# A change to a kernel

A Trainium2 kernel in Tile for eight cores. Each change is traced through the code before it is run; then its result is given, and at the end why.

## The inputs

From the reference program:

~~~python
D_MODEL = 1024
BATCH = 1
SEQ = 256
DEPTH = 1
DEC_BATCH = 1
DEC_SEQ = 512
PAST_LEN = 128
DIFF_HEADS = 4
DIFF_HEAD_DIM = 64
DIFF_WIDTH = DIFF_HEADS * 2 * DIFF_HEAD_DIM
NA_HEADS = 8
NA_HEAD_DIM = 64
NA_WIDTH = NA_HEADS * NA_HEAD_DIM
GRID_W = 64
NA_WIN_ROWS = 8
NA_WIN_COLS = 16
NA_QCB = NA_WIN_COLS
NA_KCB = 2 * NA_WIN_COLS
NA_NCB = GRID_W // NA_QCB
GATE_WIDTH = 2 * D_MODEL
IN_SPLITS = [DIFF_WIDTH, 2 * DIFF_WIDTH, 3 * DIFF_WIDTH, 3 * DIFF_WIDTH + NA_WIDTH, 3 * DIFF_WIDTH + 2 * NA_WIDTH, 3 * DIFF_WIDTH + 3 * NA_WIDTH]
IN_WIDTH = 3 * DIFF_WIDTH + 3 * NA_WIDTH + GATE_WIDTH
T5_BUCKETS = 32
T5_MAX_DIST = 128
Q_BLOCK = 128
N_EXPERTS = 16
EXPERT_FF = 2816
CAPACITY_FACTOR = 2
EPS = 1e-6
kernel_name = "hybrid_diffattn_natten_ec_encoder"
~~~

The reference program's inputs, by name, type and shape, before any split over the cores:

~~~text
x_prompt: bfloat16 [1, 256, 1024]
x_sample: bfloat16 [1, 512, 1024]
norm1_g: bfloat16 [1, 1024]
w_in: bfloat16 [1, 1024, 5120]
diff_q_norm: bfloat16 [1, 64]
diff_k_norm: bfloat16 [1, 64]
lambda_q1: bfloat16 [1, 64]
lambda_k1: bfloat16 [1, 64]
lambda_q2: bfloat16 [1, 64]
lambda_k2: bfloat16 [1, 64]
diff_subln_g: bfloat16 [1, 128]
rel_bias: bfloat16 [32, 4]
na_q_norm: bfloat16 [1, 64]
na_k_norm: bfloat16 [1, 64]
na_rpb: bfloat16 [1, 8, 15, 31]
w_branch_diff: bfloat16 [1, 512, 1024]
w_branch_na: bfloat16 [1, 512, 1024]
w_out: bfloat16 [1, 1024, 1024]
norm2_g: bfloat16 [1, 1024]
w_router: bfloat16 [1, 1024, 16]
w_expert_gate: bfloat16 [1, 16, 1024, 2816]
w_expert_up: bfloat16 [1, 16, 1024, 2816]
w_expert_down: bfloat16 [1, 16, 2816, 1024]
~~~

## The kernel

This version passes the check below. Parts that the changes do not touch are left out, as marked.

~~~python
import numpy as np
import ml_dtypes
import concourse.bass as bass
import concourse.tile as tile
from concourse import mybir
from concourse.libnrt import ArmIdentity
from concourse.replica_groups import get_dma_mask_from_physical
F32 = mybir.dt.float32
BF = mybir.dt.bfloat16
FH = mybir.dt.float16
I32 = mybir.dt.int32
ALU = mybir.AluOpType
ACTF = mybir.ActivationFunctionType
AX = mybir.AxisListType
PSUM = bass.MemoryType.PSUM
ALLG = [list(range(8))]
NEG = -1e30
EPS = 1e-6
NCELL = 37
CELL = 4096
DEPTH = 3
def input_shard_spec():
    al = ("core_a", "core_b", "hbm")
    return {
        "rel_bias": (None, ("core_a", "core_b")),
        "na_rpb": (None, al, None, None),
        "w_expert_gate": (None, al, None, None),
        "w_expert_up": (None, al, None, None),
        "w_expert_down": (None, al, None, None),
    }
def _t5_onehot():
    rel = np.arange(-511, 512)
    n = np.abs(rel)
    nf = np.maximum(n, 1).astype(np.float32)
    lg = np.log(nf / np.float32(8)) / np.float32(np.log(16.0)) * np.float32(8)
    large = np.minimum(8 + lg.astype(np.int32), 15)
    for e, b in ((8, 8), (16, 10), (32, 12), (64, 14)):
        large[n == e] = b
    bucket = np.where(rel > 0, 16, 0) + np.where(n < 8, n, large)
    oh = np.zeros((32, 1024), np.float32)
    oh[bucket, np.arange(1023)] = 1.0
    return oh
# ... lines 43 to 52 left out
    cs = np.clip(np.arange(64) - 8, 0, 48)
# ... lines 54 to 65 left out
def kernel(tc, ins, outs):
# ... lines 67 to 98 left out
    t5_d = nc.dram_tensor("t5_d", [1024], BF)
    na_d = nc.dram_tensor("na_d", [8, 63, 8], BF)
    na4_d = nc.dram_tensor("na4_d", [4, 127, 4], BF)
    from contextlib import ExitStack
    ctx = ExitStack()
    with ctx:
        ctx.enter_context(nc.allow_low_precision(reason="16-bit operands feed the PE"))
        ctx.enter_context(nc.allow_non_contiguous_dma(reason="small vectors and head slices"))
        X = ctx.enter_context(tc.tile_pool(name="mem", bufs=1, reuse_waits="tile"))
        PS = ctx.enter_context(tc.tile_pool(name="ps", bufs=1, space=PSUM))
        uid = [0]
        def T(shape, dt, name, off):
            uid[0] += 1
            return X.tile(shape, dt, name=f"{name}_{uid[0]}", offset=off)
        def nbytes(shape, dt):
            n = 4 if dt in (F32, I32) else 2
            for s in shape[1:]:
                n *= s
            return (n + 31) // 32 * 32
        class Bump:
            def __init__(self, start, end):
                self.o, self.end = start, end
            def __call__(self, shape, dt, name):
                t = T(shape, dt, name, self.take(nbytes(shape, dt)))
                return t
            def take(self, n):
                o = self.o
                self.o += (n + 31) // 32 * 32
                assert self.o <= self.end, (self.o, self.end)
                return o
        def pa(shape, dt=F32):
            return PS.tile(shape, dt, tag="pa", name="pa", bufs=3)
        def pb(shape, dt=F32):
            return PS.tile(shape, dt, tag="pb", name="pb", bufs=2)
        def pc(shape, dt=F32):
            return PS.tile(shape, dt, tag="pc", name="pc", bufs=3)
        S = [i * CELL for i in range(NCELL)]
        F = Bump(NCELL * CELL, 208 * 1024)
# ... lines 137 to 142 left out
        corec = F([128, 4], F32, "corec")
        g1 = F([128, 8], BF, "g1")
        g1f = F([128, 3, 8], F32, "g1f")
        gq = F([128, 2], BF, "gq")
        gqf = F([128, 2], F32, "gqf")
        gsub = F([128, 1], BF, "gsub")
        gsf = F([128, 1], F32, "gsf")
        epst = F([128, 1], F32, "epst")
        nhalf = F([128, 8], F32, "nhalf")
        lsum = F([128, 2], F32, "lsum")
# ... lines 153 to 188 left out
        ]
        wraw = T([128, 8, 704], BF, "wraw", S[13])
        wv = w_in[0].rearrange("(k p) c -> p k c", p=128)
        wj = w_in[0].rearrange("(k p) (j c) -> p k j c", p=128, c=512)
        wqk = wraw[:, :, 0:256].rearrange("p k (j h c) -> p k h j c", h=2, c=64)
        t5c = T([32, 1], BF, "t5c", S[7])
        t5oh = T([32, 1024], BF, "t5oh", S[7] + 32)
# ... lines 196 to 198 left out
        lprod = T([128, 2, 64], F32, "lprod", S[7] + 3072)
        t5row = T([1, 1024], BF, "t5row", S[8])
        nar = T([127, 80], BF, "nar", S[8] + 2048)
        junk = T([128, 1024], BF, "junk", S[9])
        mask = T([128, 5, 256], BF, "mask", o_he1)
        nc.gpsimd.memset(rpb[:], 0.0)
        nc.gpsimd.memset(onesblk[:], 0.0)
        nc.gpsimd.memset(onesblk[0:64, 0:64], 1.0 / 64)
        nc.gpsimd.memset(onesblk[64:128, 64:128], 1.0 / 64)
        nc.gpsimd.memset(onesbf[:], 1.0)
        nc.gpsimd.memset(epst[:], EPS)
        nc.gpsimd.memset(nhalf[:], -0.5)
        nc.scalar.activation(lsum[:, 0:1], epst[:], ACTF.Ln)
        nc.scalar.dma_start(out=cst[:], in_=c_h[:, :])
        nc.gpsimd.dma_start(out=g1[:], in_=ins["norm1_g"][0].rearrange("(k p) -> p k", p=128))
        for t in (1, 2):
            for i in range(2):
                nc.sync.dma_start(out=xt3[t][:, i, :], in_=xsrc[t][:, :, i, :])
        nc.scalar.dma_start(out=rpb[:, 48:79], in_=ins["na_rpb"][0, 0])
        for h in range(2):
            for j in range(2):
                nc.sync.dma_start(out=wqk[:, :, h, j, :], in_=wj[:, :, 3 * h + j, bass.ds(pid * 64, 64)])
        nc.scalar.dma_start(out=naoh[:], in_=c_naoh[:, :])
        nc.scalar.dma_start(out=t5c[:], in_=ins["rel_bias"][:, :])
        nc.scalar.dma_start(out=t5oh[:], in_=oh_t5[:, :])
        for t in (0,):
            for i in range(2):
                nc.sync.dma_start(out=xt3[t][:, i, :], in_=xsrc[t][:, :, i, :])
        nc.sync.dma_start(out=wraw[:, :, 256:384], in_=wv[:, :, bass.ds((pid // 2) * 128 + 1024, 128)])
        nc.sync.dma_start(out=wraw[:, :, 384:448], in_=wj[:, :, 5, bass.ds(pid * 64, 64)])
        nc.sync.dma_start(out=wraw[:, :, 448:704], in_=wv[:, :, bass.ds(pid * 256 + 3072, 256)])
        nc.gpsimd.dma_start(out=corec[:], in_=c_core[bass.ds(pid, 1), :, :].rearrange("a p o -> (a p) o"))
        nc.gpsimd.dma_start(out=one3[:], in_=c_one[:, :])
        for i, (a, b) in enumerate((("diff_q_norm", "na_q_norm"), ("diff_k_norm", "na_k_norm"))):
            nc.gpsimd.dma_start(out=gq[0:64, i : i + 1], in_=ins[a][0].unsqueeze(1))
            nc.gpsimd.dma_start(out=gq[64:128, i : i + 1], in_=ins[b][0].unsqueeze(1))
        for i, a in enumerate(("lambda_q1", "lambda_k1", "lambda_q2", "lambda_k2")):
            nc.gpsimd.dma_start(out=lamv[:, i, :], in_=ins[a][0:1, :].broadcast_to([128, 64]))
        m_ld = nc.sync.dma_start(out=mask[:], in_=c_mask[:, :].rearrange("p (t f) -> p t f", t=5))
        chain = []
        paced_last = []
        chain += [m_ld] * DEPTH
        def paced(out, in_):
            if paced_last:
                with tc.issue_after(paced_last[-1]):
                    d = nc.sync.dma_start(out=out, in_=in_)
            else:
                d = nc.sync.dma_start(out=out, in_=in_)
            paced_last.append(d.ins)
            if len(chain) >= DEPTH:
                tc.add_manual_dep(
                    d.ins, chain[-DEPTH].ins.name, mybir.DependencyInfo(mybir.DependencyClass.Sync, mybir.DependencyReason.DATA),
                    reason="pace",
                )
# ... lines 253 to 259 left out
        def load(idx):
            nm, e, i = loads[idx]
            cell = S[idx % NCELL]
            if nm == "down":
                q, f0 = i // 3, 8 * (i % 3)
                n = min(8, 22 - f0)
                t = T([128, n, 256], BF, "wd", cell)
                src = ins["w_expert_down"][0, e, f0 * 128 : (f0 + n) * 128, q * 256 : (q + 1) * 256].rearrange("(f p) c -> p f c", p=128)
            else:
                t = T([128, 8, 256], BF, "wg", cell)
                src = ins["w_expert_" + nm][0, e].rearrange("(k p) c -> p k c", p=128)[:, :, i * 256 : (i + 1) * 256]
            paced(t[:], src)
            wgt[nm, e, i] = t
        nc.vector.tensor_copy(out=idb[:], in_=idh)
        nc.vector.tensor_copy(out=g1f[:, 0, :], in_=g1[:])
        xT = T([128, 8, 768], BF, "xT", S[20])
        whi = T([128, 8, 512], FH, "whi", S[17])
        whg = T([128, 8, 256], FH, "whg", S[19])
# ... lines 278 to 284 left out
        rxp = sml([128, 4], F32, "rxp")
        o_nm = [sml.take(32) for _ in range(4)]
        o_den = [sml.take(32) for _ in range(4)]
        def bias_rows():
# ... lines 289 to 299 left out
            for h in range(2):
                pt = pb([1, 512])
                nc.tensor.matmul(pt[:], lhsT=t5c[:], rhs=t5oh[:, h * 512 : (h + 1) * 512], start=True, stop=True)
                nc.scalar.copy(out=t5row[:, h * 512 : (h + 1) * 512], in_=pt[:])
            nc.scalar.dma_start(out=t5_d[:].unsqueeze(0), in_=t5row[:])
        def transpose_x(t):
            pt = pc([128, 8, 128], BF)
            for k in range(8):
                nc.tensor.transpose(pt[:, k, :], x_tok[t][:, k * 128 : (k + 1) * 128], idb[:])
            if t in (3, 4, 0):
                nc.vector.tensor_copy(out=xT[:, :, t * 128 : (t + 1) * 128], in_=pt[:])
            else:
                nc.scalar.copy(out=xT[:, :, t * 128 : (t + 1) * 128], in_=pt[:])
        def warm(rhs, n, pool=None):
            lhs = idh if rhs.shape[0] == 128 else idh[0 : rhs.shape[0], 0:128]
            pw = (pool or pb)([128, 512])
            m = rhs.shape[1]
            for _ in range(n):
                nc.tensor.matmul(pw[:, 0:m], lhsT=lhs, rhs=rhs, start=True, stop=True)
# ... lines 319 to 325 left out
        for k in range(8):
            nc.vector.tensor_scalar(out=whi[:, k, 0:256], in0=wraw[:, k, 0:256], scalar1=g1f[:, 0, k : k + 1], scalar2=None, op0=ALU.mult)
        for k in range(8):
            nc.vector.scalar_tensor_tensor(
                out=wlo[:, k, :], in0=wraw[:, k, 0:256], scalar=g1f[:, 0, k : k + 1], in1=whi[:, k, 0:256],
                op0=ALU.mult, op1=ALU.subtract,
            )
        transpose_x(0)
        transpose_x(1)
        for t in (2, 3, 4, 5):
            nc.scalar.activation(junk[:], x_tok[t], ACTF.Square, accum_out=ssx[:, t : t + 1])
        for t in (0, 1):
            nc.vector.scalar_tensor_tensor(
                out=junkv[:], in0=x_tok[t], scalar=1.0, in1=x_tok[t], op0=ALU.mult, op1=ALU.mult, accum_out=ssx[:, t : t + 1]
            )
        nc.gpsimd.tensor_tensor(
            out=whi[:, :, 256:384], in0=wraw[:, :, 256:384], in1=g1f[:, 0, :].unsqueeze(2).broadcast_to([128, 8, 128]), op=ALU.mult,
        )
        for j in range(2):
            nc.gpsimd.tensor_scalar(out=g1f[:, 1 + j, :], in0=g1f[:, 0, :], scalar1=corec[:, 1 + j : 2 + j], scalar2=None, op0=ALU.mult)
            nc.gpsimd.tensor_tensor(
                out=whi[:, :, 384 + 64 * j : 448 + 64 * j], in0=wraw[:, :, 384:448],
                in1=g1f[:, 1 + j, :].unsqueeze(2).broadcast_to([128, 8, 64]), op=ALU.mult,
            )
        nc.vector.tensor_scalar(out=msx[:], in0=ssx[:], scalar1=1.0 / 1024, scalar2=EPS, op0=ALU.mult, op1=ALU.add)
        nc.vector.tensor_scalar(out=st[:, 0, :], in0=msx[:], scalar1=EPS, scalar2=None, op0=ALU.mult)
        nc.gpsimd.tensor_tensor(out=st[:, 1, :], in0=msx[:], in1=nhalf[:, 0:6], op=ALU.pow)
        rx = st[:, 1, :]
        rowt = []
        for w in range(2):
            v, r1, p3 = st[:, w, :], st1[:, w, :], st6[:, w, :, :]
            nc.vector.tensor_copy(out=p3[:, :, 0], in_=v)
            nc.vector.tensor_tensor(out=r1, in0=v, in1=p3[:, :, 0], op=ALU.subtract)
            nc.vector.tensor_copy(out=p3[:, :, 1], in_=r1)
            nc.vector.tensor_tensor(out=p3[:, :, 2], in0=r1, in1=p3[:, :, 1], op=ALU.subtract)
            pt = pc([3, 768], BF)
            for t in range(6):
                nc.tensor.transpose(pt[:, t * 128 : (t + 1) * 128], p3[:, t, :], idb[:])
            row = T([3, 768], BF, "row", o_SMr - 1568 if w else o_ye + 2048)
            nc.vector.tensor_copy(out=row[:], in_=pt[:])
            rowt.append(row)
        rowe, rowr = rowt
        HB = Bump(o_hR, o_hR + 16384)
        hq = [HB([128, 768], FH, "hq") for _ in range(2)]
        lq = [HB([128, 768], FH, "lq") for _ in range(2)]
        hk = HB([128, 768], FH, "hk")
        lk = HB([128, 768], FH, "lk")
        halves = (slice(0, 64), slice(64, 128))
        for t in (hq, lq):
            for h in range(2):
                nc.vector.memset(t[h][halves[1 - h], :], 0.0)
        vv = HB([128, 6, 256], FH, "vv")
        vo = HB([128, 3, 128], FH, "vo")
        nB = HB([128, 5, 256], BF, "nB")
        tB = T([128, 560], BF, "tB", o_ye)
        tBp = T([128, 288], BF, "tBp", o_ye + 1120)
        for t, sh in enumerate((0, -8, -16)):
            nc.gpsimd.dma_start(out=nB[:, t, :], in_=bass.AP(na_d, (sh + 16) * 8, [[8, 16], [504, 8], [1, 256]]))
        for t in range(2):
            nc.gpsimd.dma_start(out=nB[:, 3 + t, :], in_=bass.AP(na4_d, (32 - 32 * t) * 4, [[4, 32], [508, 4], [1, 256]]))
        nc.scalar.dma_start(out=tB[:], in_=bass.AP(t5_d, 0, [[1, 16], [64, 8], [1, 560]]))
        last_b = nc.scalar.dma_start(out=tBp[:], in_=bass.AP(t5_d, 256, [[1, 32], [64, 4], [1, 288]]))
        nc.gpsimd.tensor_tensor(out=nB[:], in0=nB[:], in1=mask[:], op=ALU.add)
        nc.sync.dma_start(out=xo[0:32, :], in_=x_p[0].rearrange("(r c) d -> c r d", c=64)[bass.ds(pid * 8, 8)])
        nc.sync.dma_start(out=xo[32:96, :], in_=x_s[0].rearrange("(r c) d -> c r d", c=64)[bass.ds(pid * 8, 8)])
        nc.sync.dma_start(out=g2b[:], in_=ins["norm2_g"][0:1, :].broadcast_to([96, 1024]))
        nc.gpsimd.dma_start(out=gsub[:], in_=ins["diff_subln_g"][0].unsqueeze(1))
        nc.gpsimd.dma_start(out=wr[:], in_=ins["w_router"][0].rearrange("(k p) e -> p k e", p=128))
        nc.gpsimd.dma_start(out=selt[:], in_=c_sel[bass.ds(pid, 1), :, :].rearrange("a p (t f) -> (a p) t f", t=4))
        nc.vector.tensor_copy(out=gqf[:], in_=gq[:])
        nc.vector.tensor_scalar(out=gqf[:, 0:1], in0=gqf[:, 0:1], scalar1=0.125, scalar2=None, op0=ALU.mult)
        nc.vector.tensor_scalar(out=gsf[:], in0=gsub[:], scalar1=0.8, scalar2=None, op0=ALU.mult)
        nc.gpsimd.tensor_tensor(out=lprod[:], in0=lamv[:, 0::2, :], in1=lamv[:, 1::2, :], op=ALU.mult)
        nc.vector.tensor_reduce(out=lsum[:], in_=lprod[:], axis=AX.X, op=ALU.add)
        for w, nm in ((wbd, "w_branch_diff"), (wbn, "w_branch_na")):
            wbv = ins[nm][0].rearrange("(k p) c -> p k c", p=128)
            for k in range(0, 4, 2):
                paced(w[:, k : k + 2, :], wbv[:, k : k + 2, :])
        wov = ins["w_out"][0].rearrange("(k p) c -> p k c", p=128)
        for k in range(0, 8, 2):
            paced(wo[:, k : k + 2, :], wov[:, k : k + 2, :])
        for i in range(17):
            load(i)
        for k in range(0, 8, 4):
            nc.gpsimd.tensor_tensor(
                out=whg[:, k : k + 4, :], in0=wraw[:, k : k + 4, 448:704],
                in1=g1f[:, 0, k : k + 4].unsqueeze(2).broadcast_to([128, 4, 256]), op=ALU.mult,
            )
        o_work = S[24]
        sq = T([128, 3, 512], F32, "sq", o_work)
        rs = T([128, 3, 512], F32, "rs", o_work + 6144)
        qf = T([128, 3, 512], F32, "qf", o_work + 12288)
        pq = [None] * 3
        pss = [None] * 3
        def project(dst, g, a, b):
            for i, (wt, k) in enumerate([(wt, k) for wt in (whi, wlo) for k in range(8)]):
                nc.tensor.matmul(
                    dst, lhsT=wt[:, k, g * 128 : (g + 1) * 128], rhs=xT[:, k, a:b], start=(i == 0), stop=(i == 15),
                )
        def sums(dst, src, a, b):
            nc.tensor.matmul(dst, lhsT=onesblk[:], rhs=src, start=True, stop=False)
            nc.tensor.matmul(dst, lhsT=one3[:], rhs=rowe[:, a:b], start=False, stop=True)
        def vproj(ti):
            pv = pb([128, 256])
            for k in range(8):
                nc.tensor.matmul(pv[:], lhsT=xT[:, k, ti * 128 : (ti + 1) * 128], rhs=whi[:, k, 256:512], start=(k == 0), stop=(k == 7))
            return lambda: nc.vector.tensor_scalar(out=vv[:, ti, :], in0=pv[:], scalar1=rx[:, ti : ti + 1], scalar2=None, op0=ALU.mult)
        def rstd(i):
            return nc.scalar.activation(rs[:, i, :], rs[:, i, :], ACTF.Exp, scale=-0.5)
        def scaled(i):
            if i < 2:
                nc.vector.scalar_tensor_tensor(
                    out=qf[:, i, :], in0=pq[i][:], scalar=gqf[:, i : i + 1], in1=rs[:, i, :], op0=ALU.mult, op1=ALU.mult
                )
                parts = [(i, slice(256, 768), qf[:, i, :])]
            else:
                parts = []
                for g in range(2):
                    c2 = slice(g * 256, (g + 1) * 256)
                    nc.vector.scalar_tensor_tensor(
                        out=qf[:, i, c2], in0=pq[i][:, c2], scalar=gqf[:, g : g + 1], in1=rs[:, i, c2], op0=ALU.mult, op1=ALU.mult
                    )
                    parts.append((g, slice(0, 256), qf[:, i, c2]))
            for g, cs, f in parts:
                if g == 1:
                    nc.scalar.copy(out=hk[:, cs], in_=f)
                    nc.vector.tensor_tensor(out=lk[:, cs], in0=f, in1=hk[:, cs], op=ALU.subtract)
                else:
                    for h, r in enumerate(halves):
                        fr, hr, lr = (a.rearrange("p (b t) -> p b t", t=128) for a in (f[r], hq[h][r, cs], lq[h][r, cs]))
                        nc.scalar.copy(out=hr[:, :, ::-1], in_=fr)
                        nc.vector.tensor_tensor(out=lr[:, :, ::-1], in0=fr, in1=hr[:, :, ::-1], op=ALU.subtract)
        ET = mybir.EngineType
        with tc.manual_schedule(engines={ET.PE}):
            for g in range(2):
                pq[g] = pa([128, 512])
                project(pq[g][:], g, 256, 768)
                nc.scalar.activation(sq[:, g, :], pq[g][:], ACTF.Square)
            pq[2] = pa([128, 512])
            project(pq[2][:, 0:256], 0, 0, 256)
            pr1 = pb([128, 4])
            for i in range(3):
                t0 = 320 + 128 * i
                nc.tensor.matmul(pr1[:, i : i + 1], lhsT=rowr[:, t0 : t0 + 128], rhs=one3[:, 0:1], start=True, stop=True)
            nc.vector.tensor_copy(out=rxp[:, 0:3], in_=pr1[:, 0:3])
            rxb = T([128, 768], F32, "rxb", o_he1 + 2560)
            for a, b in ((0, 256), (256, 768)):
                pt = pc([128, 512])
                nc.tensor.matmul(pt[:, 0 : b - a], lhsT=one3[:], rhs=rowr[:, a:b], start=True, stop=True)
                nc.vector.tensor_copy(out=rxb[:, a:b], in_=pt[:, 0 : b - a])
            pss[0] = pc([128, 512])
            sums(pss[0][:], sq[:, 0, :], 256, 768)
            pss[1] = pc([128, 512])
            sums(pss[1][:], sq[:, 1, :], 256, 768)
            project(pq[2][:, 256:512], 1, 0, 256)
            nc.scalar.activation(rs[:, 0, :], pss[0][:], ACTF.Ln)
            o1 = nc.scalar.activation(rs[:, 1, :], pss[1][:], ACTF.Ln)
            with tc.issue_after(o1.ins):
                rstd(0)
                o2 = rstd(1)
                nc.scalar.activation(sq[:, 2, :], pq[2][:], ACTF.Square)
            scaled(0)
            scaled(1)
            vproj(2)()
            pss[2] = pc([128, 512])
            for g in range(2):
                sums(pss[2][:, g * 256 : (g + 1) * 256], sq[:, 2, g * 256 : (g + 1) * 256], 0, 256)
            with tc.issue_after(o2.ins):
                o3 = nc.scalar.activation(rs[:, 2, :], pss[2][:], ACTF.Ln)
            with tc.issue_after(o3.ins):
                rstd(2)
                nc.scalar.activation(lsum[:], lsum[:], ACTF.Exp)
            vproj(3)()
            scaled(2)
        def vodd(i):
            t0 = 320 + 128 * i
            pv = pb([128, 128])
            for k in range(8):
                nc.tensor.matmul(pv[:], lhsT=xT[:, k, t0 : t0 + 128], rhs=whi[:, k, 384:512], start=(k == 0), stop=(k == 7))
            return lambda: nc.vector.tensor_scalar(out=vo[:, i, :], in0=pv[:], scalar1=rxp[:, i : i + 1], scalar2=None, op0=ALU.mult)
        gS = T([128, 8, 2, 96], FH, "gS", S[23])
        AB = Bump(o_work, S[29])
        o_pr = [AB.take(1024) for _ in range(4)]
        o_pTn = [AB.take(512) for _ in range(4)]
        pT_s = None
        o_pTs = AB.take(4096)
        o_pTp = AB.take(1024)
        pT_s = T([128, 4, 512], FH, "pTs", o_pTs)
        pT_p = T([128, 2, 256], FH, "pTp", o_pTp)
        gt0 = AB.take(4096)
        dl, nl = 0, 1
        units = []
        for i in range(4):
            units.append(dict(
                rows=dl, q=256 + 128 * i, k=(256, 768), dst=pT_s[:, :, i * 128 : (i + 1) * 128],
                bias=tB[:, 48 - 16 * i : 560 - 16 * i].rearrange("p (r c) -> p c r", r=8), pv="ds" if i == 3 else None,
            ))
        jobs = [(256 + 128 * j, 256 + 8 * k0, bi, k0) for j, (k0, bi) in enumerate(((0, 0), (8, 1), (24, 1), (32, 2)))]
        ns = []
        for q0, k0, bi, kk in jobs:
            if kk in (8, 24):
                vt = [vo[:, (kk - 8) // 16, :], vo[:, (kk - 8) // 16 + 1, :]]
            else:
                vt = [vv[:, 2 + kk // 16, 128:256], vv[:, 3 + kk // 16, 128:256]]
            ns.append(dict(rows=nl, q=q0, k=(k0, k0 + 256), bias=nB[:, bi, :], vt=vt, pv="n"))
        npr = []
        for i in range(2):
            npr.append(dict(rows=nl, q=128 * i, k=(0, 256), bias=nB[:, 3 + i, :], vt=[vv[:, 0, 128:256], vv[:, 1, 128:256]], pv="n"))
        dp = []
        for i in range(2):
            dp.append(dict(
                rows=dl, q=128 * i, k=(0, 256), dst=pT_p[:, :, i * 128 : (i + 1) * 128],
                bias=tBp[:, 32 - 32 * i : 288 - 32 * i].rearrange("p (r c) -> p c r", r=4), pv="dp" if i == 1 else None,
            ))
        units = [units[0], units[1], ns[0], units[2], ns[1], units[3], ns[2], dp[0], ns[3], dp[1], npr[0], npr[1]]
        def scores(u, i):
            n = u["k"][1] - u["k"][0]
            sc = pa([128, 512])
            r, ks, qs = u["rows"], slice(*u["k"]), slice(u["q"], u["q"] + 128)
            nc.tensor.matmul(sc[:, 0:n], lhsT=hq[r][:, qs], rhs=hk[:, ks], start=True, stop=False)
            nc.tensor.matmul(sc[:, 0:n], lhsT=lq[r][:, qs], rhs=hk[:, ks], start=False, stop=False)
            nc.tensor.matmul(sc[:, 0:n], lhsT=hq[r][:, qs], rhs=lk[:, ks], start=False, stop=True)
            u["sc"], u["n"] = sc, n
        def expo(u, i):
            n, sc = u["n"], u["sc"]
            nm = T([128, 1], F32, "nm", o_nm[i % 4])
            den = T([128, 1], F32, "den", o_den[i % 4])
            pr = T([128, 512], FH, "pr", o_pr[i % 4])
            b = u["bias"]
            sv = sc[:, 0:n] if len(b.shape) == 2 else sc[:, 0:n].rearrange("p (c r) -> p c r", r=b.shape[2])
            nc.vector.tensor_tensor_reduce(
                out=sv, in0=sv, in1=b, scale=-1.0, scalar=3e38, op0=ALU.add, op1=ALU.min, accum_out=nm[:]
            )
            nc.scalar.activation(pr[:, 0:n], sc[:, 0:n], ACTF.Exp, bias=nm[:], scale=-1.0, accum_out=den[:])
            u["pr"], u["den"] = pr, den
        def norm(u, i):
            n, pr, den = u["n"], u["pr"], u["den"]
            nc.vector.reciprocal(out=den[:], in_=den[:])
            nc.vector.tensor_scalar(out=pr[:, 0:n], in0=pr[:, 0:n], scalar1=den[:], scalar2=None, op0=ALU.mult)
        def transp(u, i):
            n, pr = u["n"], u["pr"]
            pt = pb([128, 4, 128], FH)
            for j in range(n // 128):
                nc.tensor.transpose(pt[:, j, :], pr[:, j * 128 : (j + 1) * 128], idh)
            u["pt"] = pt
        def copy_pt(u, i):
            n, pt = u["n"], u["pt"]
            if "dst" in u:
                dst = u["dst"]
            else:
                pTn = T([128, 2, 128], FH, "pTn", o_pTn[i % 4])
                dst = pTn[:]
            if i % 2:
                nc.vector.tensor_copy(out=dst, in_=pt[:, 0 : n // 128, ::-1])
            else:
                nc.scalar.copy(out=dst, in_=pt[:, 0 : n // 128, ::-1])
            u["pT"] = dst
        def attend(u, i):
            if u["pv"] == "n":
                py = pc([128, 128])
                for j in range(2):
                    nc.tensor.matmul(py[:], lhsT=u["vt"][j], rhs=u["pT"][:, j, :], start=(j == 0), stop=(j == 1))
                q0 = u["q"]
                if q0 < 256:
                    od, o = oS[:, q0 // 32 : q0 // 32 + 4, 1, 0:32], 4
                else:
                    od, o = oS[:, (q0 - 256) // 64 : (q0 - 256) // 64 + 2, 1, 32:96], 2
                u["ev"] = lambda: nc.vector.tensor_copy(out=od, in_=py[:].rearrange("p (o i) -> p o i", o=o))
            elif u["pv"] is not None:
                src, vt0, nt = (pT_s, 2, 4) if u["pv"] == "ds" else (pT_p, 0, 2)
                po = pc([128, 512])
                m = nt * 128
                for j in range(nt):
                    nc.tensor.matmul(po[:, 0:m], lhsT=vv[:, vt0 + j, 0:128], rhs=src[:, j, :], start=(j == 0), stop=(j == nt - 1))
                od = oS[:, :, 0, 0:32] if nt == 2 else oS[:, :, 0, 32:96]
                u["ev"] = lambda: nc.scalar.copy(out=od, in_=po[:, 0:m].rearrange("p (o t) -> p o t", o=8))
        def gate(g, a, b):
            n = b - a
            pg = pa([128, 512])
            for k in range(8):
                nc.tensor.matmul(
                    pg[:, 0:n], lhsT=whg[:, k, g * 128 : (g + 1) * 128], rhs=xT[:, k, a:b], start=(k == 0), stop=(k == 7),
                )
            def ev():
                gt = T([128, 512], F32, "gt", gt0 + 2048 * g)
                nc.vector.tensor_tensor(out=gt[:, 0:n], in0=pg[:, 0:n], in1=rxb[:, a:b], op=ALU.mult)
                dst = gS[:, :, g, 0:32] if a == 0 else gS[:, :, g, 32:96]
                return nc.scalar.activation(dst, gt[:, 0:n].rearrange("p (o t) -> p o t", o=8), ACTF.Tanh, scale=0.5)
            return ev
        fill = {
            0: lambda: vproj(4), 1: lambda: vproj(5), 2: lambda: vodd(0), 3: lambda: vodd(1), 4: lambda: vodd(2),
            5: lambda: vproj(0), 6: lambda: vproj(1),
        }
        nu = len(units)
        fev = {}
        with tc.manual_schedule(engines={ET.PE, ET.DVE, ET.Activation}):
            late = []
            for i in range(nu + 3):
                if 2 <= i < nu + 2:
                    transp(units[i - 2], i - 2)
                if i < nu:
                    scores(units[i], i)
                if 1 <= i <= nu:
                    norm(units[i - 1], i - 1)
                if 2 <= i < nu + 2:
                    copy_pt(units[i - 2], i - 2)
                if i < nu:
                    expo(units[i], i)
                if 3 <= i and "ev" in units[i - 3]:
                    units[i - 3]["ev"]()
                if i - 1 in fev:
                    fev.pop(i - 1)()
                if i in fill:
                    fev[i] = fill[i]()
                if i == 6:
                    nc.vector.tensor_scalar(
                        out=nlam[:], in0=lsum[:, 1:2], scalar1=lsum[:, 0:1], scalar2=-0.2, op0=ALU.subtract, op1=ALU.add
                    )
                if i in (nu - 1, nu):
                    late.append(gate(i - nu + 1, 0, 256))
                if 2 <= i < nu + 2:
                    attend(units[i - 2], i - 2)
            for g in range(2):
                late.append(gate(g, 256, 768))
                late[g]()
            for g in range(2):
                last_t = late[2 + g]()
        with tc.issue_after(last_t.ins):
            nc.scalar.activation(lsum[:, 0:1], epst[:], ACTF.Ln)
        load(17)
        def fl(t):
            return t[:].rearrange("p a b c -> p (a b c)") if len(t.shape) == 4 else t[:].rearrange("p a b -> p (a b)")
        A2A = dict(rearrange="R p (S f) -> S p (R f)", sizes={"f": 192})
        AG = dict(repeat="R p f -> S p R f")
        with tc.collective(replica_groups=ALLG, shared_outs=[fl(oR), fl(gR)], sems=2) as cc:
            s0, s1 = cc.sems
            i0 = cc.remote_dma_broadcast_einops(fl(oR), fl(oS), remote_sem=s0, **A2A)
            cc.wait_inc(s0, i0, acquire=[fl(oR)])
            i1 = cc.remote_dma_broadcast_einops(fl(gR), fl(gS), remote_sem=s1, **A2A)
            cc.wait_inc(s1, i1, acquire=[fl(gR)])
            chain += [cc.triggers[0]] * DEPTH
        load(18)
        chain += [last_t] * DEPTH
        for i in range(19, 27):
            load(i)
        M = Bump(o_he0, o_he0 + 4224 + 6144 + 1600 + 3072 + 4096)
        am = M([128, 4, 96], F32, "am")
        yN = M([128, 4, 96], FH, "yN")
        asq = M([128, 4, 96], BF, "asq")
        rsa = M([128, 4, 96], F32, "rsa")
        yD = M([128, 4, 96], FH, "yD")
        mT = M([128, 8, 96], FH, "mT")
        mt = [M([128, 4, 96], F32, "mt") for _ in range(4)]
        nc.vector.scalar_tensor_tensor(out=am[:], in0=oR[:, 1::2, 0, :], scalar=nlam[:], in1=oR[:, 0::2, 0, :], op0=ALU.mult, op1=ALU.add)
        nc.vector.tensor_tensor(out=asq[:], in0=am[:], in1=am[:], op=ALU.mult)
        nc.vector.tensor_tensor(out=yN[:], in0=oR[:, 0::2, 1, :], in1=oR[:, 1::2, 1, :], op=ALU.add)
        pss_ = pb([128, 384])
        nc.tensor.matmul(pss_[:], lhsT=onesbf[:], rhs=asq[:].rearrange("p a b -> p (a b)"), start=True, stop=True)
        rsaf = rsa[:].rearrange("p a b -> p (a b)")
        nc.scalar.activation(rsaf, pss_[:], ACTF.Ln, scale=1.0 / 128, bias=epst[:])
        nc.scalar.activation(rsaf, rsaf, ACTF.Exp, scale=-0.5)
        nc.vector.scalar_tensor_tensor(out=yD[:], in0=am[:], scalar=gsf[:], in1=rsa[:], op0=ALU.mult, op1=ALU.mult)
        bns, bds = [], []
        for h in range(2):
            bn = pa([128, 4, 96])
            bns.append(bn)
            for c in range(4):
                cc_ = slice((h * 4 + c) * 128, (h * 4 + c + 1) * 128)
                for k in range(4):
                    nc.tensor.matmul(bn[:, c, :], lhsT=wbn[:, k, cc_], rhs=yN[:, k, :], start=(k == 0), stop=(k == 3))
            nc.vector.scalar_tensor_tensor(
                out=mt[2 * h][:], in0=gR[:, 4 + 2 * h : 6 + 2 * h, :, :].rearrange("p a b c -> p (a b) c"), scalar=1.0, in1=bn[:],
                op0=ALU.add, op1=ALU.mult,
            )
        warm(yN[:].rearrange("p a b -> p (a b)"), 6)
        for h in range(2):
            bd = pc([128, 4, 96])
            for c in range(4):
                cc_ = slice((h * 4 + c) * 128, (h * 4 + c + 1) * 128)
                for k in range(4):
                    nc.tensor.matmul(bd[:, c, :], lhsT=wbd[:, k, cc_], rhs=yD[:, k, :], start=(k == 0), stop=(k == 3))
            nc.vector.scalar_tensor_tensor(
                out=mt[2 * h + 1][:], in0=gR[:, 2 * h : 2 * h + 2, :, :].rearrange("p a b c -> p (a b) c"), scalar=1.0, in1=bd[:],
                op0=ALU.add, op1=ALU.mult,
            )
            nc.vector.tensor_tensor(out=mT[:, h * 4 : h * 4 + 4, :], in0=mt[2 * h][:], in1=mt[2 * h + 1][:], op=ALU.add)
# ... lines 712 to 716 left out
        xg = M([96, 1024], F32, "xg")
        warm(yD[:].rearrange("p a b -> p (a b)"), 7, pa)
        px = [pb([96, 512]), pb([96, 512])]
        for kh in range(2):
            for h in range(2):
                for k in range(4 * kh, 4 * kh + 4):
                    tp = nc.tensor.matmul(px[h][:], lhsT=mT[:, k, :], rhs=wo[:, k, h * 512 : (h + 1) * 512], start=(k == 0), stop=(k == 7))
        with tc.issue_after(tp.ins):
            warm(mT[:, 0:5, :].rearrange("p a b -> p (a b)"), 8, pa)
        for h in range(2):
            hc = slice(h * 512, (h + 1) * 512)
            nc.vector.scalar_tensor_tensor(out=x2[:, hc], in0=px[h][:], scalar=0.5, in1=xo[:, hc], op0=ALU.mult, op1=ALU.add)
            junk2 = T([96, 512], BF, "junk2", o_he0 + 1024 * h)
# ... lines 730 to 762 left out
        nc.vector.reciprocal(out=den[:], in_=den[:])
# ... lines 764 to 793 left out
        with tc.manual_schedule(engines={ET.PE}):
# ... lines 795 to 810 left out
            OH = T([96, 8, 2, 96], FH, "OH", o_he1)
            GW = T([96, 8, 2, 96], BF, "GW", o_he1 + 3072)
# ... lines 813 to 828 left out
            def pick(k, r):
                nc.tensor.matmul(
                    px6[k % 6][:, k // 6, :], lhsT=hR[:, k // 4, r, (k % 4) * 128 : (k % 4 + 1) * 128],
                    rhs=OH[:, r, :, :].rearrange("p a b -> p (a b)"), start=(r == 0), stop=(r == 7),
                )
# ... lines 834 to 848 left out
        SM = T([96, 8, 2, 96], BF, "SM", o_oR)
        SMr = T([96, 8, 2, 96], BF, "SMr", o_SMr)
        def scatter_mats():
            for j in range(2):
                pt = pb([96, 8, 96], BF)
                for r in range(8):
                    nc.tensor.transpose(pt[:, r, :], GW[:, r, j, :], idb[0:96, 0:96])
                nc.vector.tensor_copy(out=SM[:, :, j, :], in_=pt[:])
            with tc.collective(replica_groups=ALLG, shared_outs=[fl(SMr)], sems=1) as cc:
                (rv,) = cc.sems
                inc = cc.remote_dma_broadcast_einops(fl(SMr), fl(SM), remote_sem=rv, **A2A)
                cc.wait_inc(rv, inc, acquire=[fl(SMr)])
# ... lines 861 to 866 left out
        o1 = outs[1][0].rearrange("(r R c) d -> c r R d", R=8, c=8)
        nsem = 0
        for e in range(2):
# ... lines 870 to 887 left out
            def down(q):
                py = pb([128, 2, 96])
                for c in range(2):
                    for f in range(22):
                        nc.tensor.matmul(
                            py[:, c, :], lhsT=wgt["down", e, 3 * q + f // 8][:, f % 8, c * 128 : (c + 1) * 128], rhs=he[:, f, :],
                            start=(f == 0), stop=(f == 21),
                        )
                yT[q] = T([128, 2, 96], BF, "yT", o_yT + 384 * (q % 2))
                nc.vector.tensor_copy(out=yT[q][:], in_=py[:])
            def stream(q, mid):
                py = pb([96, 256])
                for f in range(22):
                    nc.tensor.matmul(
                        py[:], lhsT=he[:, f, :], rhs=wgt["down", e, 3 * q + f // 8][:, f % 8, :], start=(f == 0), stop=(f == 21),
                    )
                    if f == 7:
                        mid()
                nc.vector.tensor_copy(out=ye[:, q, :], in_=py[:])
            def turn(q):
                pt = pc([96, 256], BF)
                for c in range(2):
                    nc.tensor.transpose(pt[:, c * 128 : (c + 1) * 128], yT[q][:, c, :], idb[:])
                nc.scalar.copy(out=ye[:, q, :], in_=pt[:])
            def combine(q):
                acc = pc([96, 256])
                for r in range(8):
                    nc.tensor.matmul(acc[:], lhsT=SMr[:, r, e, :], rhs=yeR[e][:, q, r, :], start=(r == 0), stop=(r == 7))
                qs = slice(q * 256, (q + 1) * 256)
                nc.vector.tensor_tensor(out=x2[:, qs] if e == 0 else fS[:, q, :], in0=acc[:], in1=x2[:, qs], op=ALU.add)
            def send(dst, src, q):
                inc = cc.remote_dma_broadcast_einops(dst[:, q, :, :], src[:, q, :], remote_sem=cc.sems[nsem], **AG)
                cc.wait_inc(cc.sems[nsem], inc, acquire=[dst[:, q, :, :]])
            if e == 0:
                with tc.collective(replica_groups=ALLG, shared_outs=[yeR[e][:]], sems=4) as cc:
# ... lines 923 to 974 left out
~~~

## The check

Each version is built for the chip and then run in the instruction-level simulator with its race detector on. The run must end, and the outputs must be finite and agree with the reference within bounds. A version can fail by a data race, a semaphore race, a deadlock, NaN or inf, wrong values, a read of memory that it has not written, or a refusal by the build. The simulator fills memory that was never written with NaN and refuses most reads of bytes that still belong to an earlier tile. Tile gives a tile its slot at its first write; tiles of one tag take their slots in the order in which the code first writes them, while other ready work may be reordered; a deadlock over slots is found when the kernel is built. The race detector takes semaphore waits and drains, with what follows from them, as order. Queue order serves between TensorE's matmuls and transposes, except in the row-tile case below; on another engine it does not order a compute instruction's write after an earlier compute instruction's read, whatever the distance. It also counts as data races, when nothing orders them, two engines on one PSUM bank and 32-partition quadrant, reads included; two matmuls from different row tiles of one tiling mode into one bank and quadrant; and two Pool instructions in which different Q7 cores both read or both write the same 16 partitions, the cores being counted from each operand's start partition. A wait on an engine's compute instruction covers its earlier compute instructions. Most reads of SBUF or PSUM bytes last written under another tensor's name are refused, padding included.

## Change 1, to the kernel above

~~~diff
--- before.py
+++ after.py
@@ -208,7 +208,7 @@
         nc.gpsimd.memset(onesbf[:], 1.0)
         nc.gpsimd.memset(epst[:], EPS)
         nc.gpsimd.memset(nhalf[:], -0.5)
-        nc.scalar.activation(lsum[:, 0:1], epst[:], ACTF.Ln)
+        nc.scalar.activation(lsum[:, 0:1], epst[:], ACTF.Sqrt)
         nc.scalar.dma_start(out=cst[:], in_=c_h[:, :])
         nc.gpsimd.dma_start(out=g1[:], in_=ins["norm1_g"][0].rearrange("(k p) -> p k", p=128))
         for t in (1, 2):
@@ -341,12 +341,9 @@
         nc.gpsimd.tensor_tensor(
             out=whi[:, :, 256:384], in0=wraw[:, :, 256:384], in1=g1f[:, 0, :].unsqueeze(2).broadcast_to([128, 8, 128]), op=ALU.mult,
         )
-        for j in range(2):
-            nc.gpsimd.tensor_scalar(out=g1f[:, 1 + j, :], in0=g1f[:, 0, :], scalar1=corec[:, 1 + j : 2 + j], scalar2=None, op0=ALU.mult)
-            nc.gpsimd.tensor_tensor(
-                out=whi[:, :, 384 + 64 * j : 448 + 64 * j], in0=wraw[:, :, 384:448],
-                in1=g1f[:, 1 + j, :].unsqueeze(2).broadcast_to([128, 8, 64]), op=ALU.mult,
-            )
+        nc.gpsimd.tensor_tensor(
+            out=whi[:, :, 384:448], in0=wraw[:, :, 384:448], in1=g1f[:, 0, :].unsqueeze(2).broadcast_to([128, 8, 64]), op=ALU.mult,
+        )
         nc.vector.tensor_scalar(out=msx[:], in0=ssx[:], scalar1=1.0 / 1024, scalar2=EPS, op0=ALU.mult, op1=ALU.add)
         nc.vector.tensor_scalar(out=st[:, 0, :], in0=msx[:], scalar1=EPS, scalar2=None, op0=ALU.mult)
         nc.gpsimd.tensor_tensor(out=st[:, 1, :], in0=msx[:], in1=nhalf[:, 0:6], op=ALU.pow)
@@ -413,8 +410,10 @@
             )
         o_work = S[24]
         sq = T([128, 3, 512], F32, "sq", o_work)
-        rs = T([128, 3, 512], F32, "rs", o_work + 6144)
-        qf = T([128, 3, 512], F32, "qf", o_work + 12288)
+        rs2_ = T([128, 2, 512], F32, "rs", o_work + 6144)
+        qf2_ = T([128, 2, 512], F32, "qf", o_work + 10240)
+        rs = [rs2_[:, 0, :], rs2_[:, 1, :], T([128, 512], F32, "rsp", o_work + 15360)[:]]
+        qf = [qf2_[:, 0, :], qf2_[:, 1, :], T([128, 512], F32, "qfp", o_work + 17408)[:]]
         pq = [None] * 3
         pss = [None] * 3
         def project(dst, g, a, b):
@@ -425,36 +424,37 @@
         def sums(dst, src, a, b):
             nc.tensor.matmul(dst, lhsT=onesblk[:], rhs=src, start=True, stop=False)
             nc.tensor.matmul(dst, lhsT=one3[:], rhs=rowe[:, a:b], start=False, stop=True)
+        def own_half(out, pv, r):
+            nc.vector.scalar_tensor_tensor(
+                out=out.rearrange("p (a c) -> p a c", a=2), in0=pv.unsqueeze(1).broadcast_to([128, 2, 64]), scalar=r,
+                in1=corec[:, 1:3].unsqueeze(2).broadcast_to([128, 2, 64]), op0=ALU.mult, op1=ALU.mult,
+            )
         def vproj(ti):
-            pv = pb([128, 256])
+            pv = pb([128, 192])
             for k in range(8):
-                nc.tensor.matmul(pv[:], lhsT=xT[:, k, ti * 128 : (ti + 1) * 128], rhs=whi[:, k, 256:512], start=(k == 0), stop=(k == 7))
-            return lambda: nc.vector.tensor_scalar(out=vv[:, ti, :], in0=pv[:], scalar1=rx[:, ti : ti + 1], scalar2=None, op0=ALU.mult)
-        def rstd(i):
-            return nc.scalar.activation(rs[:, i, :], rs[:, i, :], ACTF.Exp, scale=-0.5)
+                nc.tensor.matmul(pv[:], lhsT=xT[:, k, ti * 128 : (ti + 1) * 128], rhs=whi[:, k, 256:448], start=(k == 0), stop=(k == 7))
+            def ev():
+                nc.scalar.activation(vv[:, ti, 0:128], pv[:, 0:128], ACTF.Copy, scale=rx[:, ti : ti + 1])
+                own_half(vv[:, ti, 128:256], pv[:, 128:192], rx[:, ti : ti + 1])
+            return ev
+        def rms(i):
+            o = nc.scalar.activation(rs[i], pss[i][:], ACTF.Sqrt)
+            nc.vector.reciprocal(out=rs[i], in_=rs[i])
+            return o
         def scaled(i):
-            if i < 2:
+            for g in (i,) if i < 2 else range(2):
+                c2 = slice(0, 512) if i < 2 else slice(g * 256, (g + 1) * 256)
                 nc.vector.scalar_tensor_tensor(
-                    out=qf[:, i, :], in0=pq[i][:], scalar=gqf[:, i : i + 1], in1=rs[:, i, :], op0=ALU.mult, op1=ALU.mult
+                    out=qf[i][:, c2], in0=pq[i][:, c2], scalar=gqf[:, g : g + 1], in1=rs[i][:, c2], op0=ALU.mult, op1=ALU.mult
                 )
-                parts = [(i, slice(256, 768), qf[:, i, :])]
-            else:
-                parts = []
-                for g in range(2):
-                    c2 = slice(g * 256, (g + 1) * 256)
-                    nc.vector.scalar_tensor_tensor(
-                        out=qf[:, i, c2], in0=pq[i][:, c2], scalar=gqf[:, g : g + 1], in1=rs[:, i, c2], op0=ALU.mult, op1=ALU.mult
-                    )
-                    parts.append((g, slice(0, 256), qf[:, i, c2]))
-            for g, cs, f in parts:
-                if g == 1:
-                    nc.scalar.copy(out=hk[:, cs], in_=f)
-                    nc.vector.tensor_tensor(out=lk[:, cs], in0=f, in1=hk[:, cs], op=ALU.subtract)
-                else:
-                    for h, r in enumerate(halves):
-                        fr, hr, lr = (a.rearrange("p (b t) -> p b t", t=128) for a in (f[r], hq[h][r, cs], lq[h][r, cs]))
-                        nc.scalar.copy(out=hr[:, :, ::-1], in_=fr)
-                        nc.vector.tensor_tensor(out=lr[:, :, ::-1], in0=fr, in1=hr[:, :, ::-1], op=ALU.subtract)
+        def split_q(h, cs, f):
+            r = halves[h]
+            fr, hr, lr = (a.rearrange("p (b t) -> p b t", t=128) for a in (f[r], hq[h][r, cs], lq[h][r, cs]))
+            nc.scalar.copy(out=hr[:, :, ::-1], in_=fr)
+            nc.vector.tensor_tensor(out=lr[:, :, ::-1], in0=fr, in1=hr[:, :, ::-1], op=ALU.subtract)
+        def split_k(cs, f):
+            nc.scalar.copy(out=hk[:, cs], in_=f)
+            nc.vector.tensor_tensor(out=lk[:, cs], in0=f, in1=hk[:, cs], op=ALU.subtract)
         ET = mybir.EngineType
         with tc.manual_schedule(engines={ET.PE}):
             for g in range(2):
@@ -478,31 +478,26 @@
             pss[1] = pc([128, 512])
             sums(pss[1][:], sq[:, 1, :], 256, 768)
             project(pq[2][:, 256:512], 1, 0, 256)
-            nc.scalar.activation(rs[:, 0, :], pss[0][:], ACTF.Ln)
-            o1 = nc.scalar.activation(rs[:, 1, :], pss[1][:], ACTF.Ln)
-            with tc.issue_after(o1.ins):
-                rstd(0)
-                o2 = rstd(1)
-                nc.scalar.activation(sq[:, 2, :], pq[2][:], ACTF.Square)
+            rms(0)
+            rms(1)
+            nc.scalar.activation(sq[:, 2, :], pq[2][:], ACTF.Square)
             scaled(0)
             scaled(1)
-            vproj(2)()
+            split_q(0, slice(256, 768), qf[0])
+            split_k(slice(256, 768), qf[1])
             pss[2] = pc([128, 512])
             for g in range(2):
                 sums(pss[2][:, g * 256 : (g + 1) * 256], sq[:, 2, g * 256 : (g + 1) * 256], 0, 256)
-            with tc.issue_after(o2.ins):
-                o3 = nc.scalar.activation(rs[:, 2, :], pss[2][:], ACTF.Ln)
+            o3 = rms(2)
             with tc.issue_after(o3.ins):
-                rstd(2)
                 nc.scalar.activation(lsum[:], lsum[:], ACTF.Exp)
-            vproj(3)()
-            scaled(2)
+            split_q(1, slice(256, 768), qf[0])
         def vodd(i):
             t0 = 320 + 128 * i
-            pv = pb([128, 128])
+            pv = pb([128, 64])
             for k in range(8):
-                nc.tensor.matmul(pv[:], lhsT=xT[:, k, t0 : t0 + 128], rhs=whi[:, k, 384:512], start=(k == 0), stop=(k == 7))
-            return lambda: nc.vector.tensor_scalar(out=vo[:, i, :], in0=pv[:], scalar1=rxp[:, i : i + 1], scalar2=None, op0=ALU.mult)
+                nc.tensor.matmul(pv[:], lhsT=xT[:, k, t0 : t0 + 128], rhs=whi[:, k, 384:448], start=(k == 0), stop=(k == 7))
+            return lambda: own_half(vo[:, i, :], pv[:], rxp[:, i : i + 1])
         gS = T([128, 8, 2, 96], FH, "gS", S[23])
         AB = Bump(o_work, S[29])
         o_pr = [AB.take(1024) for _ in range(4)]
@@ -599,28 +594,31 @@
                     nc.tensor.matmul(po[:, 0:m], lhsT=vv[:, vt0 + j, 0:128], rhs=src[:, j, :], start=(j == 0), stop=(j == nt - 1))
                 od = oS[:, :, 0, 0:32] if nt == 2 else oS[:, :, 0, 32:96]
                 u["ev"] = lambda: nc.scalar.copy(out=od, in_=po[:, 0:m].rearrange("p (o t) -> p o t", o=8))
-        def gate(g, a, b):
-            n = b - a
-            pg = pa([128, 512])
+        def gate(g, a):
+            pg = pb([128, 256])
             for k in range(8):
                 nc.tensor.matmul(
-                    pg[:, 0:n], lhsT=whg[:, k, g * 128 : (g + 1) * 128], rhs=xT[:, k, a:b], start=(k == 0), stop=(k == 7),
+                    pg[:], lhsT=whg[:, k, g * 128 : (g + 1) * 128], rhs=xT[:, k, a : a + 256], start=(k == 0), stop=(k == 7),
                 )
             def ev():
-                gt = T([128, 512], F32, "gt", gt0 + 2048 * g)
-                nc.vector.tensor_tensor(out=gt[:, 0:n], in0=pg[:, 0:n], in1=rxb[:, a:b], op=ALU.mult)
-                dst = gS[:, :, g, 0:32] if a == 0 else gS[:, :, g, 32:96]
-                return nc.scalar.activation(dst, gt[:, 0:n].rearrange("p (o t) -> p o t", o=8), ACTF.Tanh, scale=0.5)
+                gt = T([128, 256], F32, "gt", gt0 + 1024 * (2 * g + a // 256 % 2))
+                nc.vector.tensor_tensor(out=gt[:], in0=pg[:], in1=rxb[:, a : a + 256], op=ALU.mult)
+                if a == 0:
+                    dst, o = gS[:, :, g, 0:32], 8
+                else:
+                    dst, o = gS[:, a // 64 - 4 : a // 64, g, 32:96], 4
+                return nc.scalar.activation(dst, gt[:].rearrange("p (o t) -> p o t", o=o), ACTF.Tanh, scale=0.5)
             return ev
         fill = {
-            0: lambda: vproj(4), 1: lambda: vproj(5), 2: lambda: vodd(0), 3: lambda: vodd(1), 4: lambda: vodd(2),
-            5: lambda: vproj(0), 6: lambda: vproj(1),
+            0: lambda: vproj(2), 1: lambda: vproj(3), 2: lambda: vproj(4), 3: lambda: vproj(5), 4: lambda: vodd(0),
+            5: lambda: vodd(1), 6: lambda: vodd(2), 7: lambda: vproj(0), 8: lambda: vproj(1),
         }
+        for i, (g, a) in enumerate(((0, 0), (1, 0), (0, 256), (1, 256), (0, 512), (1, 512))):
+            fill[9 + i] = lambda g=g, a=a: gate(g, a)
         nu = len(units)
         fev = {}
         with tc.manual_schedule(engines={ET.PE, ET.DVE, ET.Activation}):
-            late = []
-            for i in range(nu + 3):
+            for i in range(nu + 4):
                 if 2 <= i < nu + 2:
                     transp(units[i - 2], i - 2)
                 if i < nu:
@@ -631,27 +629,26 @@
                     copy_pt(units[i - 2], i - 2)
                 if i < nu:
                     expo(units[i], i)
-                if 3 <= i and "ev" in units[i - 3]:
+                if 3 <= i < nu + 3 and "ev" in units[i - 3]:
                     units[i - 3]["ev"]()
                 if i - 1 in fev:
-                    fev.pop(i - 1)()
+                    last_t = fev.pop(i - 1)()
                 if i in fill:
                     fev[i] = fill[i]()
+                if i == 2:
+                    scaled(2)
+                if i == 3:
+                    for h in range(2):
+                        split_q(h, slice(0, 256), qf[2][:, 0:256])
+                    split_k(slice(0, 256), qf[2][:, 256:512])
                 if i == 6:
                     nc.vector.tensor_scalar(
                         out=nlam[:], in0=lsum[:, 1:2], scalar1=lsum[:, 0:1], scalar2=-0.2, op0=ALU.subtract, op1=ALU.add
                     )
-                if i in (nu - 1, nu):
-                    late.append(gate(i - nu + 1, 0, 256))
                 if 2 <= i < nu + 2:
                     attend(units[i - 2], i - 2)
-            for g in range(2):
-                late.append(gate(g, 256, 768))
-                late[g]()
-            for g in range(2):
-                last_t = late[2 + g]()
         with tc.issue_after(last_t.ins):
-            nc.scalar.activation(lsum[:, 0:1], epst[:], ACTF.Ln)
+            nc.scalar.activation(lsum[:, 0:1], epst[:], ACTF.Sqrt)
         load(17)
         def fl(t):
             return t[:].rearrange("p a b c -> p (a b c)") if len(t.shape) == 4 else t[:].rearrange("p a b -> p (a b)")
@@ -682,8 +679,10 @@
         pss_ = pb([128, 384])
         nc.tensor.matmul(pss_[:], lhsT=onesbf[:], rhs=asq[:].rearrange("p a b -> p (a b)"), start=True, stop=True)
         rsaf = rsa[:].rearrange("p a b -> p (a b)")
-        nc.scalar.activation(rsaf, pss_[:], ACTF.Ln, scale=1.0 / 128, bias=epst[:])
-        nc.scalar.activation(rsaf, rsaf, ACTF.Exp, scale=-0.5)
+        o_rms = nc.scalar.activation(rsaf, pss_[:], ACTF.Sqrt, scale=1.0 / 128, bias=epst[:])
+        with tc.issue_after(o_rms.ins):
+            nc.scalar.activation(lsum[:, 0:1], epst[:], ACTF.Exp)
+        nc.vector.reciprocal(out=rsaf, in_=rsaf)
         nc.vector.scalar_tensor_tensor(out=yD[:], in0=am[:], scalar=gsf[:], in1=rsa[:], op0=ALU.mult, op1=ALU.mult)
         bns, bds = [], []
         for h in range(2):
~~~

### Trace

1. The hunks, in order.
- Preload: `Ln` on `lsum[:, 0:1]` becomes `Sqrt`.
- Pool products: the two masked writes of `whi` 384:448 and 448:512 become one unmasked write of 384:448. `g1f[:, 1:3]` loses its writer.
- `rs`, `qf`: each 3-row tile becomes a 2-row tile plus `rsp`/`qfp` at `o_work + 15360` and `+ 17408`.
- `own_half`, `vproj`, `rms`, `scaled`, `split_q`, `split_k` replace the old helpers. `vproj` narrows to 192 columns.
- First scheduled block: sqrt and reciprocal; `vproj(2)`, `vproj(3)` and `scaled(2)` leave it.
- `vodd`: 64 columns.
- `gate`: tag `pa` becomes `pb`, 256 columns, six calls.
- `fill` has entries 0 to 14, the loop runs `nu + 4`, `scaled(2)` sits at i = 2 and its splits at i = 3, and `late` goes.
- `rsa`: Sqrt, a dummy Exp, then a reciprocal.

2. Does anything still read `whi` 448:512 or `g1f[:, 1:3]`? The readers are the VectorE instruction that writes `wlo` (0:256), `project` (0:256), `vproj` (`whi[:, k, 256:448]`) and `vodd` (`384:448`). The remaining Pool writes give 256:384 and 384:448, and DVE gives 0:256. All columns read are written. `g1f` is read at index 0 only in the printed lines.

3. Is the mask still the same product? Before, column 384+64j carried factor `corec[:, 1+j]` on the input-channel partitions. Now `own_half` multiplies output slot a = j by `corec[:, 1:3]` on token partitions. The two agree if those columns are equal on all partitions. The lines filling `c_core` are not printed. The passing code uses the factor to select which of two 64-wide halves a core owns, and `yN` adds two cores' `oR`, so a factor varying along contraction channels would not select a half. Shapes: out [128,2,64], in0 PSUM [128,64] broadcast to [128,2,64], in1 SBUF [128,2,1] broadcast. One PSUM tensor input and a [128,1] fp32 scalar are legal on the Vector engine. `corec` has its DMA writer under that name.

4. In `vproj`, ScalarE reads `pv[:, 0:128]` and VectorE reads `pv[:, 128:192]`, in one bank. Is that a bank conflict? The Trainium skill's PSUM page says even read with read on one bank and quadrant collides unless ordered. Both reads belong to one tile, and Tile serializes same-bank pairs of two engines within a tensor, so a wait separates them. The Copy with `scale=rx[...]` takes a per-partition pointer, which the ScalarE table page allows whatever the table.

5. Bytes from `o_work`: `sq` 0–6144, `rs2_` 6144–10240, `qf2_` 10240–14336, `rsp` 15360–17408, `qfp` 17408–19456. `AB` takes 4·1024 + 4·512 + 4096 + 1024 + 4096 = 15360, so its last byte meets `rsp` without overlap. The limit S[29] is 20480 above. This matters because `rsp` and `qfp` are now read at i = 2 and 3 while `pr`, `pT_s` and later `gt` are written. `pT_s` (6144–10240) covers only `rs2_`, last read by `scaled(1)`. `pT_p` and `gt` (10240–15360) cover `qf2_`, last read by `split_q(1, ...)`, which is coded before the loop. The AB writes therefore wait on completed readers.

6. PSUM tag `pa`, 3 slots: `pq[0]`, `pq[1]`, `pq[2]`, then `sc` of units 0, 1, 2. `scaled(2)` is the last reader of `pq[2]` and stands after `scores(2)` and `expo(2)` at i = 2, with PE, DVE and ACT in written order. Does sc 2 need the slot of `pq[2]`? If slots were handed out strictly by turn, sc 2 would wait for `scaled(2)`, which queues behind `expo(2)` on DVE, which waits for sc 2: a cycle. The scheduler, however, allocates from a free pool at the first write. sc 0 takes the slot freed by `scaled(0)`, sc 1 that freed by `scaled(1)`. sc 0 is released after the Exp of `expo(0)`, coded at i = 0, so sc 2 takes that slot. sc 3 at i = 3 can take sc 1's slot, or `pq[2]`'s. No cycle follows, provided allocation is by free slot.

7. Tag `pb`, 2 slots. i = 0: fill 0. i = 1: its evacuation, then fill 1. i = 2: `transp(0)` finds fill 0's slot free; `copy_pt(0)`, evacuation of fill 1, then fill 2. A middle trip, i = 9: `transp(7)`, copy, evacuation of fill 8, gate(0,0). i = 13: `transp(11)`, copy, evacuation of fill 12, fill 13. i = 14: evacuation of 13, fill 14. i = 15: evacuation of 14, so `last_t` is the final Tanh. `vproj` returning None only overwrites `last_t` earlier. At most two are held at once, even by strict turns.

8. Are values ready where `attend` reads them? ns[0] (unit 2, i = 4) needs `vv` 2, 3, evacuated at i = 1, 2. ns[1] (unit 4, i = 6) needs `vo` 0, 1, from fills 4, 5 evacuated at i = 5, 6; the evacuation precedes `attend` in the trip. "ds" (unit 5, i = 7) needs `vv` 2–5, done by i = 4. ns[2] (i = 8) needs `vo` 1, 2, done by 7. ns[3] (i = 10) needs `vv` 4, 5. dp[1] (unit 9, i = 11) needs `vv` 0, 1, from fills 7, 8 done by 9. Every read follows its write.

9. Scores: unit 0 at i = 0 needs `hq[0]`, `hk`, `lk` at 256:768, written by `split_q(0)` and `split_k` before the loop. Unit 2 uses `hq[1]`, written by `split_q(1)` before the loop. Unit 7 is the first with columns 0:256, at i = 7, after the splits at i = 3. `qf[2][:, 0:256]` is g = 0 and 256:512 is g = 1, as the two `project` calls into `pq[2]` lay out.

10. `gate`: a = 0 writes `gS[:, :, g, 0:32]` as 8×32; a = 256 writes o 0–3 and a = 512 writes o 4–7, each 4×64 into 32:96. All of `gS` is filled. `gt` indices 2g + (0, 1, 0) stay within 4096 bytes, and the a = 512 tile reuses a = 0's bytes after its Tanh.

11. Numbers: exp(-0.5 ln v) equals 1/sqrt(v). `rms` computes Sqrt then VectorE reciprocal in place; v is a mean square plus a positive eps term, so no inf. `rsaf` keeps scale 1/128 and the eps bias. The dummy Exp writes `lsum[:, 0:1]` after `nlam` was computed at i = 6, and its only operand is `epst`.

12. Edges removed: the `issue_after(o1/o2)` edges ordered ScalarE table use only; data edges between `pss`, `rs` and `sq` are still tracked. `pc` slots for `pss` free after each Sqrt.

13. Weighing: no printed line yields a race, stale bytes or changed arithmetic. The riskiest access is sc 2 while `pq[2]` is held past it, closed by `expo(0)` releasing sc 0 to the free pool; strict rotation would make it a build deadlock. The forecast is a pass, with deadlock as the main remaining risk.

Verdict before the run: it passes the check (chance of passing: 73 in 100).

### Result

The version passed the check.

## Why change 1 passed

A near version deadlocked:

~~~text
concourse.bass_interp.DeadlockException: Deadlock detected!
Tile pTs_90_525 (needed by I-580, InstTensorCopy from kernel.py::572) is waiting for a slot of tag 'offset=104448 bytes=4096 bufs=1 align_bytes=32' of pool 'mem' (bufs=1); live tiles on the bytes of that tag's free slots: rs_86_414.
Tile pb_588 (needed by I-589, InstMatmult from kernel.py::433) is waiting for a slot of tag 'pb' (without tag= or offset=, a tile's tag is its name) of pool 'ps' (bufs=2); all of that tag's slots are held by pb_560, pb_569.
[cut]
~~~

From that version to this one (the hunks that bear on the fault; 2 others are left out):

~~~diff
--- before.py
+++ after.py
@@ -411,6 +411,8 @@
         o_work = S[24]
         sq = T([128, 3, 512], F32, "sq", o_work)
-        rs = T([128, 3, 512], F32, "rs", o_work + 6144)
-        qf = T([128, 3, 512], F32, "qf", o_work + 12288)
+        rs2_ = T([128, 2, 512], F32, "rs", o_work + 6144)
+        qf2_ = T([128, 2, 512], F32, "qf", o_work + 10240)
+        rs = [rs2_[:, 0, :], rs2_[:, 1, :], T([128, 512], F32, "rsp", o_work + 15360)[:]]
+        qf = [qf2_[:, 0, :], qf2_[:, 1, :], T([128, 512], F32, "qfp", o_work + 17408)[:]]
         pq = [None] * 3
         pss = [None] * 3
@@ -437,10 +439,12 @@
             return ev
         def rms(i):
-            return nc.scalar.activation(rs[:, i, :], pss[i][:], ACTF.Sqrt)
+            o = nc.scalar.activation(rs[i], pss[i][:], ACTF.Sqrt)
+            nc.vector.reciprocal(out=rs[i], in_=rs[i])
+            return o
         def scaled(i):
             for g in (i,) if i < 2 else range(2):
                 c2 = slice(0, 512) if i < 2 else slice(g * 256, (g + 1) * 256)
                 nc.vector.scalar_tensor_tensor(
-                    out=qf[:, i, c2], in0=pq[i][:, c2], scalar=gqf[:, g : g + 1], in1=rs[:, i, c2], op0=ALU.mult, op1=ALU.divide
+                    out=qf[i][:, c2], in0=pq[i][:, c2], scalar=gqf[:, g : g + 1], in1=rs[i][:, c2], op0=ALU.mult, op1=ALU.mult
                 )
         def split_q(h, cs, f):
@@ -480,6 +484,6 @@
             scaled(0)
             scaled(1)
-            split_q(0, slice(256, 768), qf[:, 0, :])
-            split_k(slice(256, 768), qf[:, 1, :])
+            split_q(0, slice(256, 768), qf[0])
+            split_k(slice(256, 768), qf[1])
             pss[2] = pc([128, 512])
             for g in range(2):
@@ -636,6 +640,6 @@
                 if i == 3:
                     for h in range(2):
-                        split_q(h, slice(0, 256), qf[:, 2, 0:256])
-                    split_k(slice(0, 256), qf[:, 2, 256:512])
+                        split_q(h, slice(0, 256), qf[2][:, 0:256])
+                    split_k(slice(0, 256), qf[2][:, 256:512])
                 if i == 6:
                     nc.vector.tensor_scalar(
~~~

The easiest place to break was the scratch at `o_work`, because `scaled(2)` and its splits now run inside the loop at i = 2 and i = 3, while attention tiles are written over the old scratch. The near version kept `rs` as one [128, 3, 512] tile at `o_work + 6144`, so its bytes ran to 12288. `pT_s` starts at `o_work + 6144`. Its first write, `copy_pt(0)` at i = 2, needs the whole `rs` tile released, but `scaled(2)` still reads row 2 and is coded after it in the same trip; with DVE and Activation each held in written order, `scaled(2)` queues behind the `own_half` of fill 1's evacuation, which waits for the ScalarE Copy of the same `pv` bank, and that Copy queues behind `copy_pt(0)`. The message names the two tiles: `pTs_90_525` waits on the bytes of `rs_86_414`, and the code gives `scaled(2)` as the reader that keeps `rs` live; the `pb` wait is likely a consequence.

Here `rs2_` ends at 10240 and `qf2_` at 14336. Their last readers, `scaled(1)` and `split_q(1, slice(256, 768), qf[0])`, stand before the loop. Row 2 lives in `rsp` (15360 to 17408) and `qfp` (17408 to 19456), from `AB`'s end, 15360, on. The rule, from the message, is that a tile waits for every live tile on its bytes.

On a chip. No chip run of this version is shown, and a pass in the simulator leaves that open.

The trace in hindsight. The forecast was right. Step 5 decided it: it added the bytes, gave the last readers of `rs2_` and `qf2_`, and placed `rsp` and `qfp` past `AB`. Step 13 misplaces the risk: "The riskiest access is sc 2 while `pq[2]` is held past it". The near version's message names `pTs` over `rs`, the place step 5 had closed. Step 6 left its answer to how slots are allotted, and step 7 counted the `pb` slots; the build finds deadlocks, so the pass settles both for this schedule. Step 3 rested on the unprinted contents of `c_core`; the pass settles that the masked values agree within the check's bounds.

To carry over. When a reader of scratch moves into a later scheduled loop, list each tile placed on that scratch's bytes and check that its first write is not coded ahead of the last read of any row of the old tile.
